# A change to a kernel

A Trainium2 kernel in Tile for eight cores. Each change is traced through the code before it is run; then its result is given, and at the end why.

## The inputs

From the reference program:

~~~python
D_MODEL = 1024
BATCH = 1
SEQ = 2048
DEPTH = 2
DEC_BATCH = 1
DEC_SEQ = 256
PAST_LEN = 128
N_MIXERS = 2
N_ATTN_LAYERS = (DEPTH + 1) // 2
N_FNET_LAYERS = DEPTH // 2
DA_HEADS = 8
DA_HEAD_DIM = D_MODEL // DA_HEADS // 2
DA_V_DIM = 2 * DA_HEAD_DIM
FN_GROUPS = 8
FN_GROUP_DIM = D_MODEL // FN_GROUPS
Q_BLOCK = 128
EPS = 1e-6
SUBLN_EPS = 1e-5
LAMBDA_STD = 0.1
kernel_name = "diffattn_fnet_interleaved_encoder"
_drawn_inputs = setup_float32
def setup_float32(seed: int = 0) -> dict:
    key = jax.random.key(0)
    ks = jax.random.split(key, 16)
    D = D_MODEL
    na, nf = N_ATTN_LAYERS, N_FNET_LAYERS
    nrm = jax.random.normal
    return {
        "x_prompt": nrm(ks[0], (BATCH, SEQ, D), jnp.float32),
        "x_sample": nrm(ks[1], (DEC_BATCH, DEC_SEQ, D), jnp.float32),
        "attn_norm": 1.0 + 0.01 * nrm(ks[2], (na, D), jnp.float32),
        "attn_w_in": nrm(ks[3], (na, D, 4 * D), jnp.float32) * D ** -0.5,
        "attn_lambda_q1": LAMBDA_STD * nrm(ks[4], (na, DA_HEAD_DIM), jnp.float32),
        "attn_lambda_k1": LAMBDA_STD * nrm(ks[5], (na, DA_HEAD_DIM), jnp.float32),
        "attn_lambda_q2": LAMBDA_STD * nrm(ks[6], (na, DA_HEAD_DIM), jnp.float32),
        "attn_lambda_k2": LAMBDA_STD * nrm(ks[7], (na, DA_HEAD_DIM), jnp.float32),
        "attn_subln": 1.0 + 0.01 * nrm(ks[8], (na, DA_V_DIM), jnp.float32),
        "attn_w_out": nrm(ks[9], (na, D, D), jnp.float32) * D ** -0.5,
        "fnet_norm": 1.0 + 0.01 * nrm(ks[10], (nf, D), jnp.float32),
        "fnet_w_in": nrm(ks[11], (nf, D, 2 * D), jnp.float32) * D ** -0.5,
        "fnet_w_out": nrm(ks[12], (nf, D, D), jnp.float32) * D ** -0.5,
        "final_norm": 1.0 + 0.01 * nrm(ks[13], (D,), jnp.float32),
    }
def setup_float32(seed=0):
    import zlib
    import numpy as np
    out = dict(_drawn_inputs(seed))
    spreads = {}
    factors = {'attn_norm': 5.878,
     'attn_lambda_k1': 3.78,
     'attn_lambda_q2': 3.988,
     'attn_subln': 8.0,
     'fnet_norm': 8.0,
     'final_norm': 5.483}
    for name, (base, spread) in spreads.items():
        noise = np.random.default_rng([zlib.crc32(name.encode()), seed]).standard_normal(out[name].shape)
        drawn = base * np.exp(spread * noise) if base else spread * noise
        out[name] = __import__('jax').numpy.asarray(drawn.astype(out[name].dtype))
    for name, factor in factors.items():
        out[name] = (out[name] * factor).astype(out[name].dtype)
    return out
def setup_inputs():
    return {k: jnp.asarray(v).astype(jnp.bfloat16) for k, v in setup_float32(0).items()}
~~~

## The kernel

This version passes the check below. Parts that the changes do not touch are left out, as marked.

~~~python
import numpy as np
import concourse.bass as bass
from concourse import mybir
from concourse.libnrt import PhysicalAddress
from concourse.replica_groups import logical_to_physical_core_id, get_dma_mask_from_physical
F32, F16, BF = mybir.dt.float32, mybir.dt.float16, mybir.dt.bfloat16
ALU = mybir.AluOpType
AF = mybir.ActivationFunctionType
GROUPS = [list(range(8))]
S = 2048
SS = 256
T = S + SS
D = 1024
KT = 8
OWN = 288
def input_shard_spec():
    return {}
def _tables():
# ... lines 19 to 31 left out
    sc = 8.0 / np.sqrt(256.0 * 128.0)
    ds = np.stack([np.cos(a2), -np.sin(a2)], 1) * sc
# ... lines 34 to 45 left out
def _body(tc, ins, outs):
# ... lines 47 to 50 left out
    PSUM = bass.MemoryType.PSUM
# ... lines 52 to 56 left out
        tc.add_manual_dep(dma.ins, inst.ins.name, mybir.DependencyInfo(mybir.DependencyClass.Sync, mybir.DependencyReason.DATA), reason=reason)
    def opened(outs_, sems):
        x = tc.collective(replica_groups=GROUPS, shared_outs=outs_, sems=sems)
        return x, x.__enter__()
    def a2a(cc, k, dst, src):
        inc = cc.remote_dma_broadcast_einops(dst[:], src[:], remote_sem=cc.sems[k], rearrange="R P S F -> S P R F")
        cc.wait_inc(cc.sems[k], inc, acquire=[dst[:]])
    with ExitStack() as es, nc.allow_non_contiguous_dma(reason="small loads"):
        per = es.enter_context(tc.sbuf_pool(name="per", bufs=1))
        att = es.enter_context(tc.sbuf_pool(name="att", bufs=1))
        ones_bf = per.tile([128, 128], BF, name="ones_bf")
# ... lines 68 to 74 left out
        idh = per.tile([128, 128], F16, name="idh")
        idb = per.tile([128, 128], BF, name="idb")
        qT = att.tile([128, T], F16, name="qT")
        kT = att.tile([128, T], F16, name="kT")
        V = att.tile([128, 18, 129], F16, name="V")
        zg = att.tile([128, 18, 128], F16, name="zg")
        bias = att.tile([128, 3968], F16, name="bias")
        xown = per.tile([128, KT, OWN], BF, name="xown")
        slope = per.tile([128, 1], F32, name="slope")
        neglam = per.tile([128, 1], F32, name="neglam")
        gsub = per.tile([128, 1], F32, name="gsub")
        gf = per.tile([128, KT], F32, name="gf")
        gab = per.tile([128, KT], BF, name="gab")
        gfb = per.tile([128, KT], BF, name="gfb")
        gsb = per.tile([128, 1], BF, name="gsb")
        lamv = per.tile([128, 4, 64], BF, name="lamv")
        rc = per.tile([128, 18], F32, name="rc")
        rch = per.tile([128, 18], F32, name="rch")
        rsS = per.tile([128, SS], F32, name="rsS")
        send1 = per.tile([128, 8, OWN], F16, name="send1")
        xw = es.enter_context(tc.sbuf_pool(name="xw", bufs=1))
        xT = xw.tile([128, KT, T], BF, name="xT")
        wg = xw.tile([128, KT, 4, 128], F16, name="wg")
        late = es.enter_context(tc.sbuf_pool(name="late", bufs=1, reuse_waits="tile"))
        wo = late.tile([128, KT, D], BF, name="wo")
        wo_src = ins["attn_w_out"][0].rearrange("(t p) c -> p t c", p=128)
        wi_src = ins["fnet_w_in"][0].rearrange("(t p) c -> p t c", p=128)
        with tc.tile_pool(name="aps", bufs=1, space=PSUM) as ap, tc.sbuf_pool(name="atw", bufs=1, reuse_waits="tile") as aw:
            big = lambda: ap.tile([128, 1024], F32, name="sp", bufs=3)
# ... lines 104 to 110 stand in the diff
            nc.gpsimd.dma_start(out=slope[:], in_=tb["slopes"][bass.ds(pid_g, 1), :, :].rearrange("a p o -> (a p) o"))
            nc.gpsimd.dma_start(out=gab[:], in_=ins["attn_norm"][0].rearrange("(t p) -> p t", p=128))
            for j in (1, 0):
                wbs[j] = load_w(nc.scalar, pid_a, j)
            for o, n in ((0, 256), (256, 256), (512, 512), (1024, 512), (1536, 512)):
                nc.sync.dma_start(out=xT[:, :, o:o + n], in_=xp[0, o:o + n, :], transpose=True)
            pid_s = nc.sync.partition_id()
            wbs[2] = load_w(nc.sync, pid_s, 2)
            nc.sync.dma_start(out=xT[:, :, 2048:2304], in_=xs[0], transpose=True)
            wbs[3] = load_w(nc.sync, pid_s, 3)
            for i, nm in enumerate(("attn_lambda_q1", "attn_lambda_k1", "attn_lambda_q2", "attn_lambda_k2")):
                nc.sync.dma_start(out=lamv[:, i, :], in_=ins[nm][0:1, :].to_broadcast([128, 64]))
# ... lines 123 to 125 left out
            bm = aw.tile([128, 2, 128], F16, name="bm", tag="y", bufs=2)
# ... lines 127 to 131 left out
            nc.gpsimd.memset(V[:, :, 128:129], 1.0)
            warm = aw.tile([128, 512], BF, name="warm", tag="sqj", bufs=2)
            nc.vector.memset(warm[:], 0.0)
            wp = bank()
# ... lines 136 to 139 left out
            qp0 = kq0[:, 512:1024]
            s4s = {}
            sss = {}
            def proj(out, j, o, n, ts=range(KT)):
                for t in ts:
                    nc.tensor.matmul(out, wg[:, t, j, :], xT[:, t, o:o + n], start=t == 0, stop=t == KT - 1)
            def fold_w(eng, j):
                eng.tensor_mul(wg[:, :, j, :], wbs[j][:], gab[:].unsqueeze(2).to_broadcast([128, KT, 128]))
            def squares(ci, o, n):
                sq = aw.tile([128, KT, 512], BF, name="sq", tag="sb", bufs=4)
                nc.vector.tensor_mul(sq[:, 0:4, :n], xT[:, 0:4, o:o + n], xT[:, 0:4, o:o + n])
                nc.scalar.activation(sq[:, 4:7, :n], xT[:, 4:7, o:o + n], AF.Square)
                nc.gpsimd.tensor_mul(sq[:, 7, :n], xT[:, 7, o:o + n], xT[:, 7, o:o + n])
                s4 = aw.tile([128, 4, 512], BF, name="s4", tag="pt", bufs=7)
                nc.vector.tensor_add(s4[:, :, :n], sq[:, 0:4, :n], sq[:, 4:8, :n])
                s4s[ci] = s4
            def stat(ci):
                ss = bank()
                for t in range(4):
                    nc.tensor.matmul(ss[:], ones_bf[:], s4s[ci][:, t, :], start=t == 0, stop=t == 3)
                sss[ci] = ss
            def rstd(cis):
                for ci in cis:
                    nc.scalar.activation(rs[:, 512 * ci:512 * ci + 512], sss[ci][:], AF.Ln, scale=1.0 / D, bias=epsx[:, 0:1])
                for ci in cis:
                    nc.scalar.activation(rs[:, 512 * ci:512 * ci + 512], rs[:, 512 * ci:512 * ci + 512], AF.Exp, scale=-0.5)
            def k_out(ci, ps, n=512, r=None):
                o = 512 * ci
                nc.vector.tensor_mul(kT[:, o:o + n], ps, rs[:, o:o + n] if r is None else r)
            def q_out(ci, ps, n=512, r=None):
                o = 512 * ci
                nc.vector.scalar_tensor_tensor(qT[:, o:o + n], ps, -1.0, rs[:, o:o + n] if r is None else r, op0=ALU.mult, op1=ALU.mult)
            def ln(ci):
                nc.scalar.activation(rs[:, 512 * ci:512 * ci + 512], sss[ci][:], AF.Ln, scale=1.0 / D, bias=epsx[:, 0:1])
            def ex(ci):
                nc.scalar.activation(rs[:, 512 * ci:512 * ci + 512], rs[:, 512 * ci:512 * ci + 512], AF.Exp, scale=-0.5)
# ... lines 176 to 180 left out
            squares(0, 0, 512)
            nc.vector.tensor_scalar(bias[:], bias[:], scalar1=slope[:, 0:1], scalar2=None, op0=ALU.mult)
            stat(0)
            squares(1, 512, 512)
# ... lines 185 to 187 left out
            squares(2, 1024, 512)
# ... lines 189 to 193 left out
            k_out(0, kp[0])
            q_out(0, qp0)
            k_out(1, kp[1])
            proj(kp[3], 1, 1536, 512)
            squares(3, 1536, 512)
            ln(2)
            def scores(t, c):
                sps = [big(), big()]
                for h in (0, 512):
                    for m in range(2):
                        k0 = c * 1024 + h
                        nc.tensor.matmul(sps[m][:, h:h + 512], qT[64 * m:64 * m + 64, t * 128:t * 128 + 128],
                                         kT[64 * m:64 * m + 64, k0:k0 + 512], start=True, stop=True)
                return sps
            sps00 = scores(0, 0)
            stat(3)
            ln(3)
# ... lines 211 to 219 stand in the diff
                    MX[t] = aw.tile([128, 2, 2], F32, name="mx", bufs=4)
                mx = MX[t]
                bo = 1920 - 128 * t + c * 1024
                nc.vector.tensor_tensor_reduce(
                    out=SB[t][m][:, c * 1024:c * 1024 + 1024], in0=sp[:], in1=bias[:, bo:bo + 1024], scale=0.125,
                    scalar=3e38 if c == 0 else mx[:, m, 0:1], op0=ALU.add, op1=ALU.min, accum_out=mx[:, m, c:c + 1])
            def softmax(t, m, split=1):
                p = aw.tile([128, 2048], F16, name="p", bufs=3)
                pt = aw.tile([128, 16, 128], F16, name="pt", bufs=7)
                n = 2048 // split
                for i in range(split):
                    nc.scalar.activation(p[:, n * i:n * i + n], SB[t][m][:, n * i:n * i + n], AF.Exp, scale=-1.0, bias=MX[t][:, m, 1:2])
                    nc.sync.dma_start_transpose(out=pt[:, 16 // split * i:16 // split * (i + 1), :], in_=p[:, n * i:n * i + n])
                PT[t, m] = pt
            events = {}
# ... lines 235 to 272 stand in the diff
                def u0():
                    dg = aw.tile([128, 2, 128], F32, name="dg", tag="sqj", bufs=2)
                    nc.gpsimd.tensor_mul(dg[:], idb[:].unsqueeze(1).to_broadcast([128, 2, 128]), rc[:, 16:18].unsqueeze(2).to_broadcast([128, 2, 128]))
                    hold["dg"] = dg
                def u1():
                    rp = bank((128, 256))
                    nc.tensor.matmul(rp[:], ones_f[:], hold["dg"][:].rearrange("p a b -> p (a b)"), start=True, stop=True)
                    nc.scalar.copy(rsS[:], rp[:])
# ... lines 281 to 293 stand in the diff
                    def f():
                        if m == 0 and k0 == 0:
                            OS[t] = bank((128, 2, 129))
                        for kb in range(k0, k0 + 8):
                            nc.tensor.matmul(OS[t][:, m, :], PT[t, m][:, kb, :], V[:, kb, :], start=kb == 0, stop=kb == 15)
                        if m == 1 and k0 == 8:
                            pv_done(t)
                    return f
# ... lines 302 to 315 stand in the diff
                zb = zg[:, g[0]:g[0] + n]
                def c1():
                    r = aw.tile([128, 4, 2], F32, name="r", bufs=2)
                    nc.vector.reciprocal(r[:, :n], O[:, :n, :, 128])
# ... lines 320 to 327 stand in the diff
                        nc.gpsimd.tensor_add(dd[:, :n], pr[:, :n, 0], pr[:, :n, 1])
                        nc.gpsimd.tensor_mul(pr[:, :n, 0], dd[:, :n], dd[:, :n])
                        hold["pr"] = pr
                    hold["dd"] = dd
                def c2():
                    dd = hold["dd"]
                    st = aw.tile([128, 4], F32, name="st", bufs=2)
                    rr = aw.tile([128, 4], F32, name="rr", bufs=2)
                    y = aw.tile([128, 4, 128], F16, name="y", bufs=2)
# ... lines 337 to 350 stand in the diff
                def c3():
# ... lines 352 to 362 stand in the diff
                else:
                    later(1, c1)
                    later(4, c2)
                    later(8, c3)
            def sample_scores():
                SB[16] = aw.tile([128, 2, 2, 256], F32, name="sbS", tag="sb", bufs=4)
                MX[16] = aw.tile([128, 2, 2], F32, name="mx", bufs=4)
                for t in (16, 17):
                    sp = big()
                    for m in range(2):
                        nc.tensor.matmul(sp[:, 512 * m:512 * m + 256], qT[64 * m:64 * m + 64, t * 128:t * 128 + 128],
                                         kT[64 * m:64 * m + 64, 2048:2304], start=True, stop=True)
                    for m in range(2):
                        bo = 1920 - 128 * (t - 16)
                        nc.vector.tensor_tensor_reduce(
                            out=SB[16][:, t - 16, m], in0=sp[:, 512 * m:512 * m + 256], in1=bias[:, bo:bo + 256], scale=0.125,
                            scalar=3e38, op0=ALU.add, op1=ALU.min, accum_out=MX[16][:, t - 16, m:m + 1])
            def sample_softmax():
                p = aw.tile([128, 2, 2, 256], F16, name="pS", tag="p", bufs=3)
                pt = aw.tile([128, 8, 128], F16, name="ptS", tag="pt", bufs=7)
                for t in range(2):
                    for m in range(2):
                        nc.scalar.activation(p[:, t, m], SB[16][:, t, m], AF.Exp, scale=-1.0, bias=MX[16][:, t, m:m + 1])
                nc.sync.dma_start_transpose(out=pt[:], in_=p[:].rearrange("p a b c -> p (a b c)"))
                PT[16] = pt
            def sample_pv_units():
                def mk(t):
                    def f():
                        OS[t] = bank((128, 2, 129))
                        for m in range(2):
                            for kb in range(2):
                                nc.tensor.matmul(OS[t][:, m, :], PT[16][:, 4 * (t - 16) + 2 * m + kb, :], V[:, 16 + kb, :], start=kb == 0, stop=kb == 1)
                        pv_done(t)
                    return f
# ... lines 397 to 403 stand in the diff
                    q.pop(0)()
            def lambdas():
                lj = aw.tile([128, 64], F32, name="lj", tag="sqj", bufs=2)
                ls = aw.tile([128, 2], F32, name="ls")
                for i in range(2):
                    nc.vector.tensor_tensor_reduce(out=lj[:], in0=lamv[:, 2 * i, :], in1=lamv[:, 2 * i + 1, :], scale=1.0, scalar=0.0,
                                                   op0=ALU.mult, op1=ALU.add, accum_out=ls[:, i:i + 1])
                nc.scalar.activation(ls[:], ls[:], AF.Exp)
                nc.vector.tensor_tensor(neglam[:], ls[:, 1:2], ls[:, 0:1], op=ALU.subtract)
                nc.vector.tensor_scalar(neglam[:], neglam[:], scalar1=-0.2, scalar2=None, op0=ALU.add)
            def prelude():
                sc = bank((128, 18))
                for b in range(16):
                    for t in range(4):
                        nc.tensor.matmul(sc[:, b:b + 1], s4s[b // 4][:, t, 128 * (b % 4):128 * (b % 4) + 128], ones_bf[:, 0:1], start=t == 0, stop=t == 3)
                columns(sc, 0, 16)
            def columns(sc, b0, nb):
                nc.vector.tensor_scalar(rc[:, b0:b0 + nb], sc[:, :nb], scalar1=1.0 / D, scalar2=1e-6, op0=ALU.mult, op1=ALU.add)
                nc.gpsimd.tensor_tensor(rc[:, b0:b0 + nb], rc[:, b0:b0 + nb], nhalf[:, 0:nb], op=ALU.pow)
                nc.gpsimd.tensor_scalar(rch[:, b0:b0 + nb], rc[:, b0:b0 + nb], scalar1=0.5, scalar2=None, op0=ALU.mult)
            def prelude_sample():
                sc = bank((128, 2))
                for b in range(2):
                    for t in range(4):
                        nc.tensor.matmul(sc[:, b:b + 1], s4s[4][:, t, 128 * b:128 * b + 128], ones_bf[:, 0:1], start=t == 0, stop=t == 3)
                columns(sc, 16, 2)
            fold_w(nc.vector, 2)
            wsteps = [(wo, wo_src, i, slice(0, D)) for i in range(KT)]
            for t in range(16):
                for s in range(2):
                    h = half[0]
                    sps = sps00 if h == 0 else scores(t, s)
                    for f in events.pop(h, ()):
                        f()
                    for m in range(2):
                        ttr(t, s, m, sps[m])
                    if h == 0:
                        prelude()
# ... lines 442 to 456 stand in the diff
                        lambdas()
                    if h == 19:
                        sample_scores()
                    if h == 16:
                        nc.gpsimd.tensor_copy(xown[:, :, 0:128], xT[:, :, bass.ds(pid_g * 128, 128)])
                        nc.gpsimd.tensor_copy(xown[:, :, 128:256], xT[:, :, bass.ds(pid_g * 128 + 1024, 128)])
                        nc.gpsimd.tensor_copy(xown[:, :, 256:288], xT[:, :, bass.ds(pid_g * 32 + 2048, 32)])
# ... lines 464 to 474 stand in the diff
                    else:
                        run(others, 2 if t < 3 or t in (5, 8) else 1)
# ... lines 477 to 484 stand in the diff
                        f()
                    run(pv_units(t)[2 * m:2 * m + 2], 2)
                    half[0] += 1
            recv1 = att.tile([128, 8, OWN], F16, name="recv1", tag="V")
            x1, c1 = opened([recv1[:]], 1)
            while events:
                for f in events.pop(half[0], ()):
                    f()
                half[0] += 1
            a2a(c1, 0, recv1, send1)
            x1.__exit__(None, None, None)
        _post(tc, ins, outs, es, locals())
def _post(tc, ins, outs, es, env):
    nc = tc.nc
    ENG = mybir.EngineType
    PSUM = bass.MemoryType.PSUM
    names = ("tb", "att", "xw", "late", "wo", "wi", "wi_src", "recv1", "xown", "gf", "ones_bf", "epsx", "nhalf", "idb", "after", "opened", "a2a")
    (tb, att, xw, late, wo, wi, wi_src, recv1, xown, gf, ones_bf, epsx, nhalf, idb, after, opened, a2a) = [env[k] for k in names]
    post = es.enter_context(tc.sbuf_pool(name="post", bufs=1, reuse_waits="tile"))
    dft = post.tile([128, 8, 4, 512], F16, name="dft")
    wf = post.tile([128, KT, D], BF, name="wf")
    csn = post.tile([128, 2, 256], F16, name="csn")
    ny = post.tile([128, 1], F16, name="ny")
    dsm = post.tile([128, 2, 2, 256], F16, name="dsm")
    m32 = post.tile([128, 128], F32, name="m32")
    x2 = post.tile([128, KT, OWN], F32, name="x2")
    x2p = post.tile([128, KT, OWN], BF, name="x2p")
    xg = xw.tile([128, KT, OWN], BF, name="xg", tag="wg")
    send2 = att.tile([128, 8, OWN], F16, name="send2", tag="qT")
    recv2 = att.tile([128, 8, OWN], F16, name="recv2", tag="kT")
# ... lines 515 to 521 stand in the diff
    x2c, c2 = opened([recv2[:]], 1)
    ss = b2()
    for c in range(KT):
        ps = b1()
        for h in range(KT):
            mm = nc.tensor.matmul(ps[:, :OWN], wo[:, h, c * 128:(c + 1) * 128], recv1[:, h, :], start=h == 0, stop=h == KT - 1)
        if c == 0:
# ... lines 529 to 532 left out
            for t in range(0, KT, 4):
                nc.sync.dma_start(out=wi[:, t:t + 4, D:2 * D], in_=wi_src[:, t:t + 4, D:2 * D])
# ... lines 535 to 537 left out
        nc.scalar.activation(xg[:, c, :], x2[:, c, :], AF.Copy, scale=gf[:, c:c + 1])
        sq = post.tile([128, OWN], BF, name="sq2", bufs=3)
        nc.scalar.activation(sq[:], x2[:, c, :], AF.Square)
        if c >= 1:
            nc.tensor.matmul(ss[:, :OWN], ones_bf[:], sqp[:], start=c == 1, stop=False)
        sqp = sq
        o, i = parity(x2p[:, c], x2[:, c])
        for two in range(2):
            nc.gpsimd.tensor_copy(o[:, two], i[:, two])
        nc.gpsimd.tensor_copy(x2p[:, c, 256:288], x2[:, c, 256:288])
# ... lines 548 to 550 left out
    def proj(c):
        ps = b1()
        for t in range(KT):
            mm = nc.tensor.matmul(ps[:, :OWN], wi[:, t, c * 128:(c + 1) * 128], xg[:, t, :], start=t == 0, stop=t == KT - 1)
        return ps, mm
    ups = []
    for g in range(8):
        ups.append(proj(g)[0])
        if g == 0:
            nc.tensor.matmul(ss[:, :OWN], ones_bf[:], sqp[:], start=False, stop=True)
            nc.scalar.activation(lnp[:], ss[:, :OWN], AF.Ln, scale=1.0 / D, bias=epsx[:, 0:1])
            nc.scalar.activation(r2[:], lnp[:], AF.Exp, scale=-0.5)
# ... lines 563 to 565 left out
    def zproj(g):
        ps, mm = proj(8 + g)
        zn = post.tile([128, OWN], F16, name="zn", bufs=3)
        nc.vector.tensor_mul(zn[:], ps[:, :OWN], r2[:])
        th = post.tile([128, OWN], F16, name="th", bufs=3)
        nc.scalar.activation(th[:], zn[:], AF.Tanh, scale=0.5)
        o, i = parity(sz[:, g], th)
        _, j = parity(sz[:, g], zn)
        nc.vector.scalar_tensor_tensor(o, i, 1.0, j, op0=ALU.add, op1=ALU.mult)
        nc.vector.scalar_tensor_tensor(sz[:, g, 256:288], th[:, 256:288], 1.0, zn[:, 256:288], op0=ALU.add, op1=ALU.mult)
    for g in range(3):
        zproj(g)
    s3e = post.tile([128, 8, 160], BF, name="s3e")
    s3o = post.tile([128, 8, 128], BF, name="s3o")
    r3e = post.tile([128, 8, 160], BF, name="r3e")
    r3o = post.tile([128, 8, 128], BF, name="r3o")
    XA = post.tile([128, 2, 8, 256], F16, name="XA")
    XS = post.tile([128, 2, 256], F16, name="XS")
    us = post.tile([128, 256], F16, name="us")
    q = post.tile([128, 2, 512], F32, name="q")
    x3c, c3 = opened([r3e[:], r3o[:]], 2)
    nc.gpsimd.tensor_copy(us[:].rearrange("p (r i) -> p r i", r=8), recv2[:, :, 256:288])
    def group_dft(f):
        for R in range(0, 8, 2):
            xa = b1((128, 2, 256))
            for i in range(2):
                mm = nc.tensor.matmul(xa[:, i, :], recv2[:, R + i, 0:128], csn[:, 0, :], start=True, stop=False, skip_group_check=True)
                nc.tensor.matmul(xa[:, i, :], recv2[:, R + i, 128:256], csn[:, f, :], start=False, stop=True, skip_group_check=True)
            if R % 4:
                nc.scalar.copy(XA[:, f, R:R + 2], xa[:])
# ... lines 596 to 598 left out
    def seq_dft(par, misc):
# ... lines 600 to 603 left out
        nc.scalar.copy(q[:, par, :], Q[:])
# ... lines 605 to 617 left out
    for h in range(2):
        dd = nc.sync.dma_start(out=wf[:, 4 * h:4 * h + 4, :], in_=ins["fnet_w_out"][0].rearrange("(t p) c -> p t c", p=128)[:, 4 * h:4 * h + 4, :])
        after(dd, mm, "after the second exchange")
    xa = b1((128, 2, 256))
    for f in range(2):
        nc.tensor.matmul(xa[:, f, :], us[:, 128 * f:128 * f + 128], csn[:, 0, :], start=True, stop=True, skip_group_check=True)
    nc.scalar.copy(XS[:], xa[:])
    zproj(3)
    misc = b1()
    n = 0
    for t in range(2):
        for j in range(2):
            nc.tensor.matmul(misc[:, 0:256], XS[:, t, 128 * j:128 * j + 128], dsm[:, t, j, :], start=n == 0, stop=n == 3)
            n += 1
    for R in range(8):
        nc.tensor.matmul(misc[:, 256:257], XA[:, 0, R, 0:128], ny[:], start=R == 0, stop=R == 7, skip_group_check=True)
# ... lines 634 to 649 stand in the diff
    nc.sync.dma_start(out=fg[:], in_=ins["final_norm"][None, :].to_broadcast([128, D]))
    fgS = post.tile([128, 256], BF, name="fgS")
# ... lines 652 to 661 stand in the diff
    sts = [post.tile([128, 3], F32, name="fst%d" % i) for i in range(3)]
    def final_mm(i):
# ... lines 664 to 680 stand in the diff
        pS[0] = ps
        for j in range(4):
            for c in range(2):
                nc.tensor.matmul(ps[32 * j:32 * j + 32, 128 * c:128 * c + 128], x2p[:, 2 * j + c, 256:288], idb[:], start=c == 0, stop=False,
                                 skip_group_check=True, tile_position=(0, 32 * j))
        for g in range(8):
            for j in range(4):
                nc.tensor.matmul(ps[32 * j:32 * j + 32, 0:256], gz[:, g, 256:288], wf[:, g, 256 * j:256 * j + 256], start=False, stop=g == 7,
                                 skip_group_check=True, tile_position=(0, 32 * j))
        junk = post.tile([128, 512], BF, name="junk", bufs=2)
        nc.scalar.activation(junk[:, 0:256], ps[:, 0:256], AF.Square, accum_out=sts[2][:, 0:1])
    def sample_norm():
        ps, st = pS[0], sts[2]
        nc.tensor.matmul(ps[:, 384:385], m32[:], st[:, 0:1], start=True, stop=True, skip_group_check=True)
# ... lines 695 to 705 stand in the diff
            phys = lambda r: logical_to_physical_core_id(arm.logical - rank + r, node)
# ... lines 707 to 718 stand in the diff
    gate(256, 32, r3e, 128)
    final_mm(0)
    sample_mm()
    gate(128, 128, r3o, 0)
    final_norm(0)
    send(0)
    sample_norm()
    send(1)
    final_mm(1)
    final_norm(1)
    send(2)
    x4c.__exit__(None, None, None)
    op = outs[0][0].rearrange("(h r i two) d -> two h i r d", h=2, r=8, two=2)
# ... lines 732 to 743 stand in the diff
~~~

## The check

Each version is built for the chip and then run in the instruction-level simulator with its race detector on. The run must end, and the outputs must be finite and agree with the reference within bounds. A version can fail by a data race, a semaphore race, a deadlock, NaN or inf, wrong values, a read of memory that it has not written, or a refusal by the build. The simulator fills memory that was never written with NaN and refuses most reads of bytes that still belong to an earlier tile. Tile gives a tile its slot at its first write; tiles of one tag take their slots in the order in which the code first writes them, while other ready work may be reordered; a deadlock over slots is found when the kernel is built. The race detector takes semaphore waits and drains, with what follows from them, as order. Queue order serves between TensorE's matmuls and transposes, except in the row-tile case below; on another engine it does not order a compute instruction's write after an earlier compute instruction's read, whatever the distance. It also counts as data races, when nothing orders them, two engines on one PSUM bank and 32-partition quadrant, reads included; two matmuls from different row tiles of one tiling mode into one bank and quadrant; and two Pool instructions in which different Q7 cores both read or both write the same 16 partitions, the cores being counted from each operand's start partition. A wait on an engine's compute instruction covers its earlier compute instructions. Most reads of SBUF or PSUM bytes last written under another tensor's name are refused, padding included.

## Change 1, to the kernel above

~~~diff
--- before.py
+++ after.py
@@ -104,7 +104,7 @@
             bank = lambda shape=(128, 512), dt=F32: ap.tile(list(shape), dt, name="ob", bufs=2)
             rs = aw.tile([128, S], F32, name="rs")
             def load_w(eng, pid, j):
-                wb = aw.tile([128, KT, 128], BF, name="wb%d" % j, tag="raw", bufs=3)
+                wb = aw.tile([128, KT, 128], BF, name="wb%d" % j, tag="ost", bufs=2)
                 eng.dma_start(out=wb[:], in_=w_in[0, :, bass.ds(pid * 128 + j * 1024, 128)].rearrange("(t p) c -> p t c", p=128))
                 return wb
             wbs = {}
@@ -211,9 +211,9 @@
             ex(2)
             ex(3)
             PT, OS, SB, MX, ost = {}, {}, {}, {}, {}
-            groups = [[0, 1, 2, 3], [4, 5, 6, 7], [8, 9, 10], [16, 17], [11], [12], [13], [14], [15]]
+            groups = [[0, 1, 2, 3], [4, 5, 6, 7], [8, 9, 10], [16, 17], [11, 12, 13], [14], [15]]
             group_of = {t: g for g in groups for t in g}
-            TAIL = (11, 12, 13, 14, 15)
+            TAIL = (11, 14, 15)
             def ttr(t, c, m, sp):
                 if t not in SB:
                     SB[t] = [aw.tile([128, 2048], F32, name="sb", bufs=4) for _ in range(2)]
@@ -235,38 +235,47 @@
             def later(n, f):
                 events.setdefault(half[0] + n, []).append(f)
             half = [0]
+            pend = []
+            def evac(f):
+                if 6 <= half[0] < 32:
+                    pend.append(f)
+                else:
+                    f()
             def vz_units(kind, blks):
                 hold = {}
                 nb, b0 = len(blks), blks[0]
                 j = 2 if kind == "v" else 3
                 def unit(i):
                     if i == 0:
-                        hold["ps"] = bank((128, 4, 128))
+                        hold["ps"] = bank((128, 2, 128))
                     b = blks[i]
                     for t in range(KT):
                         nc.tensor.matmul(hold["ps"][:, i, :], xT[:, t, b * 128:b * 128 + 128], wg[:, t, j, :], start=t == 0, stop=t == KT - 1)
                     if i == nb - 1:
-                        raw = aw.tile([128, 4, 128], F32, name="raw", bufs=3)
-                        nc.scalar.copy(raw[:, :nb], hold["ps"][:, :nb])
-                        sc = rc[:, b0:b0 + nb].unsqueeze(2).to_broadcast([128, nb, 128])
-                        if kind == "v":
-                            later(1, lambda: nc.gpsimd.tensor_mul(V[:, b0:b0 + nb, 0:128], raw[:, :nb], sc))
-                        else:
-                            th = aw.tile([128, 4, 128], F16, name="th", bufs=2)
-                            for k in range(nb):
-                                nc.scalar.activation(th[:, k], hold["ps"][:, k], AF.Tanh, scale=rch[:, b0 + k:b0 + k + 1])
-                            def rest():
-                                nc.gpsimd.tensor_mul(raw[:, :nb], raw[:, :nb], sc)
-                                nc.gpsimd.tensor_mul(th[:, :nb], th[:, :nb], raw[:, :nb])
-                                nc.gpsimd.tensor_add(zg[:, b0:b0 + nb], th[:, :nb], raw[:, :nb])
-                            later(1, rest)
+                        evac(drain)
+                def drain():
+                    ps = hold["ps"]
+                    raw = aw.tile([128, 2, 128], F32, name="raw", bufs=4)
+                    nc.scalar.copy(raw[:, :nb], ps[:, :nb])
+                    sc = rc[:, b0:b0 + nb].unsqueeze(2).to_broadcast([128, nb, 128])
+                    if kind == "v":
+                        later(1, lambda: nc.gpsimd.tensor_mul(V[:, b0:b0 + nb, 0:128], raw[:, :nb], sc))
+                    else:
+                        th = aw.tile([128, 2, 128], F16, name="th", bufs=3)
+                        for k in range(nb):
+                            nc.scalar.activation(th[:, k], ps[:, k], AF.Tanh, scale=rch[:, b0 + k:b0 + k + 1])
+                        def rest():
+                            nc.gpsimd.tensor_mul(raw[:, :nb], raw[:, :nb], sc)
+                            nc.gpsimd.tensor_mul(th[:, :nb], th[:, :nb], raw[:, :nb])
+                            nc.gpsimd.tensor_add(zg[:, b0:b0 + nb], th[:, :nb], raw[:, :nb])
+                        later(1, rest)
                 return lambda: [unit(i) for i in range(nb)]
             def q_units(ci):
                 def unit(h):
                     ps = bank((128, 256))
                     o = 512 * ci + 256 * h
                     proj(ps[:], 0, o, 256)
-                    nc.vector.scalar_tensor_tensor(qT[:, o:o + 256], ps[:], -1.0, rs[:, o:o + 256], op0=ALU.mult, op1=ALU.mult)
+                    evac(lambda: nc.vector.scalar_tensor_tensor(qT[:, o:o + 256], ps[:], -1.0, rs[:, o:o + 256], op0=ALU.mult, op1=ALU.mult))
                 return [lambda: unit(0), lambda: unit(1)]
             def sample_kq_units():
                 hold = {}
@@ -281,13 +290,13 @@
                 def u2():
                     ps = bank((128, 256))
                     proj(ps[:], 1, 2048, 256)
-                    k_out(4, ps[:], 256, rsS[:])
+                    evac(lambda: k_out(4, ps[:], 256, rsS[:]))
                 def u3():
                     ps = bank((128, 256))
                     proj(ps[:], 0, 2048, 256)
-                    q_out(4, ps[:], 256, rsS[:])
-                later(3, u0)
-                later(5, u1)
+                    evac(lambda: q_out(4, ps[:], 256, rsS[:]))
+                later(6, u0)
+                later(8, u1)
                 return [u2, u3]
             def pv_units(t):
                 def mk(m, k0):
@@ -302,14 +311,16 @@
                 return [mk(m, k0) for m in range(2) for k0 in (0, 8)]
             def pv_done(t):
                 g = group_of[t]
-                if t in TAIL:
+                if t in (14, 15):
                     group_done(g, OS[t][:].unsqueeze(1))
                     return
-                if t == g[0]:
-                    ost[g[0]] = aw.tile([128, 4, 2, 129], F32, name="ost", bufs=2)
-                nc.scalar.copy(ost[g[0]][:, t - g[0]], OS[t][:])
-                if t == g[-1]:
-                    group_done(g, ost[g[0]])
+                def drain():
+                    if t == g[0]:
+                        ost[g[0]] = aw.tile([128, 4, 2, 129], F32, name="ost", bufs=2)
+                    nc.scalar.copy(ost[g[0]][:, t - g[0]], OS[t][:])
+                    if t == g[-1]:
+                        group_done(g, ost[g[0]])
+                evac(drain)
             def group_done(g, O):
                 n = len(g)
                 hold = {}
@@ -320,8 +331,10 @@
                     nc.vector.tensor_scalar(r[:, :n, 1], r[:, :n, 1], scalar1=neglam[:, 0:1], scalar2=None, op0=ALU.mult)
                     dd = aw.tile([128, 4, 128], F32, name="dd", bufs=2)
                     if g[0] in TAIL:
-                        nc.vector.tensor_scalar(dd[:, 0], O[:, 0, 0, 0:128], scalar1=r[:, 0, 0:1], scalar2=None, op0=ALU.mult)
-                        nc.vector.scalar_tensor_tensor(dd[:, 0], O[:, 0, 1, 0:128], r[:, 0, 1:2], dd[:, 0], op0=ALU.mult, op1=ALU.add)
+                        for i in range(n):
+                            nc.vector.tensor_scalar(dd[:, i], O[:, i, 0, 0:128], scalar1=r[:, i, 0:1], scalar2=None, op0=ALU.mult)
+                        for i in range(n):
+                            nc.vector.scalar_tensor_tensor(dd[:, i], O[:, i, 1, 0:128], r[:, i, 1:2], dd[:, i], op0=ALU.mult, op1=ALU.add)
                     else:
                         pr = aw.tile([128, 4, 2, 128], F32, name="pr", bufs=1)
                         nc.gpsimd.tensor_mul(pr[:, :n], O[:, :n, :, 0:128], r[:, :n].unsqueeze(3).to_broadcast([128, n, 2, 128]))
@@ -337,14 +350,16 @@
                     hold["y"] = y
                     if g[0] in TAIL:
                         sqj = aw.tile([128, 128], F32, name="sqj", bufs=2)
-                        nc.vector.tensor_tensor_reduce(out=sqj[:], in0=dd[:, 0], in1=dd[:, 0], scale=1.0 / 128, scalar=1e-5,
-                                                       op0=ALU.mult, op1=ALU.add, accum_out=st[:, 0:1])
+                        for i in range(n):
+                            nc.vector.tensor_tensor_reduce(out=sqj[:], in0=dd[:, i], in1=dd[:, i], scale=1.0 / 128, scalar=1e-5,
+                                                           op0=ALU.mult, op1=ALU.add, accum_out=st[:, i:i + 1])
                     else:
                         nc.vector.tensor_reduce(st[:, :n], hold["pr"][:, :n, 0], axis=mybir.AxisListType.X, op=ALU.add)
                         nc.vector.tensor_scalar(st[:, :n], st[:, :n], scalar1=1.0 / 128, scalar2=1e-5, op0=ALU.mult, op1=ALU.add)
                     nc.gpsimd.tensor_tensor(rr[:, :n], st[:, :n], nhalf[:, :n], op=ALU.pow)
                     if g[0] in TAIL:
-                        nc.vector.scalar_tensor_tensor(y[:, 0], dd[:, 0], rr[:, 0:1], zb[:, 0], op0=ALU.mult, op1=ALU.mult)
+                        for i in range(n):
+                            nc.vector.scalar_tensor_tensor(y[:, i], dd[:, i], rr[:, i:i + 1], zb[:, i], op0=ALU.mult, op1=ALU.mult)
                     else:
                         nc.gpsimd.tensor_mul(dd[:, :n], dd[:, :n], rr[:, :n].unsqueeze(2).to_broadcast([128, n, 128]))
                         nc.gpsimd.tensor_mul(y[:, :n], dd[:, :n], zb)
@@ -352,11 +367,13 @@
                     yp = bank((128, 4, 128), F16)
                     for i in range(n):
                         nc.tensor.transpose(yp[:, i], hold["y"][:, i], idh[:])
-                    if g[0] >= 16:
-                        nc.scalar.activation(send1[:, :, 256:288], yp[:, 0:2].rearrange("p a (b c) -> p (a b) c", c=32), AF.Copy, scale=gsub[:, 0:1])
-                    else:
-                        half, r0 = (0, g[0]) if g[0] < 8 else (128, g[0] - 8)
-                        nc.scalar.activation(send1[:, r0:r0 + n, half:half + 128], yp[:, :n], AF.Copy, scale=gsub[:, 0:1])
+                    def drain():
+                        if g[0] >= 16:
+                            nc.scalar.activation(send1[:, :, 256:288], yp[:, 0:2].rearrange("p a (b c) -> p (a b) c", c=32), AF.Copy, scale=gsub[:, 0:1])
+                        else:
+                            half_, r0 = (0, g[0]) if g[0] < 8 else (128, g[0] - 8)
+                            nc.scalar.activation(send1[:, r0:r0 + n, half_:half_ + 128], yp[:, :n], AF.Copy, scale=gsub[:, 0:1])
+                    evac(drain)
                 if g[0] in TAIL:
                     later(1, lambda: (c1(), c2()))
                     later(2, c3)
@@ -397,7 +414,7 @@
                 return [mk(16), mk(17)]
             vu = [vz_units("v", [b, b + 1]) for b in range(0, 18, 2)]
             zu = [vz_units("z", [b, b + 1]) for b in range(0, 18, 2)]
-            others = vu + q_units(1) + zu[0:2] + sample_kq_units() + q_units(2) + zu[2:4] + q_units(3) + zu[4:6] + zu[8:9] + zu[6:8]
+            others = vu + q_units(1) + zu[0:2] + q_units(2) + sample_kq_units() + zu[2:4] + q_units(3) + zu[4:6] + zu[8:9] + zu[6:8]
             pvq = []
             def run(q, k):
                 for _ in range(min(k, len(q))):
@@ -442,15 +459,19 @@
                         k_out(2, kp[2])
                         k_out(3, kp[3])
                         run(others, 3)
-                        squares(4, 2048, 256)
                         nc.gpsimd.tensor_copy(idb[:], idh[:])
                         fold_w(nc.gpsimd, 3)
                         nc.gpsimd.tensor_copy(gf[:], gfb[:])
                         nc.gpsimd.tensor_scalar(gsub[:], gsb[:], scalar1=0.4, scalar2=None, op0=ALU.mult)
-                    if h == 1:
+                    if h == 2:
+                        squares(4, 2048, 256)
+                    if h == 4:
                         prelude_sample()
                     if t > 0:
                         softmax(t - 1, s)
+                    late_, pend[:] = pend[:], []
+                    for f in late_:
+                        f()
                     if h == 21:
                         sample_softmax()
                     if h == 3:
@@ -464,11 +485,11 @@
                     if s and t >= 2 and wsteps:
                         tl, src, i, cols = wsteps.pop(0)
                         nc.sync.dma_start(out=tl[:, i, cols], in_=src[:, i, cols])
-                    if h == 28:
+                    if h == 29:
                         assert not others
                         wi = xw.tile([128, KT, 2 * D], BF, name="wi", tag="xT")
-                    if h >= 28:
-                        i = 2 * (h - 28)
+                    if h in (29, 30):
+                        i = 2 * (h - 29)
                         nc.sync.dma_start(out=wi[:, i:i + 2, 0:D], in_=wi_src[:, i:i + 2, 0:D])
                     if t >= 3 and s == 0:
                         run(pv_units(t - 3), 4)
@@ -477,8 +498,13 @@
                     if h == 23:
                         run(sample_pv_units(), 2)
                     half[0] += 1
+            for f in pend:
+                f()
+            half[0] = 32
             softmax(15, 0, 2)
             softmax(15, 1, 2)
+            for i in (4, 6):
+                nc.sync.dma_start(out=wi[:, i:i + 2, 0:D], in_=wi_src[:, i:i + 2, 0:D])
             for t, ms in ((13, (0, 1)), (14, (0, 1)), (15, (0, 1))):
                 for m in ms:
                     for f in events.pop(half[0], ()):
@@ -515,7 +541,7 @@
     sz = att.tile([128, 8, OWN], F16, name="sz", tag="zg")
     pp = es.enter_context(tc.tile_pool(name="pps", bufs=1, space=PSUM))
     b1 = lambda shape=(128, 512): pp.tile(list(shape), F32, name="b1", bufs=4)
-    b2 = lambda: pp.tile([128, D], F32, name="b2", bufs=2)
+    b2 = lambda: pp.tile([128, 512], F32, name="b2", bufs=4)
     def parity(dst, src):
         return (dst[:, 0:256].rearrange("p (two h i) -> p two h i", two=2, h=2),
                 src[:, 0:256].rearrange("p (h i two) -> p two h i", h=2, two=2))
@@ -634,16 +660,17 @@
     nc.scalar.copy(s3e[:, :, 128:160], misc[:, 0:256].rearrange("p (r i) -> p r i", r=8))
     seq_dft(0, misc)
     a2a(c3, 0, r3e, s3e)
+    for g in range(4, 8):
+        zproj(g)
     group_dft(1)
     seq_dft(1, None)
     a2a(c3, 1, r3o, s3o)
     x3c.__exit__(None, None, None)
-    for g in range(4, 8):
-        zproj(g)
     gz = att.tile([128, 8, OWN], BF, name="gz", tag="qT")
     Y = att.tile([128, 2, D], BF, name="Y", tag="bias")
     YS = post.tile([128, 256], BF, name="YS")
-    G = [late.tile([128, 8, D], BF, name="G0", tag="wo"), xw.tile([128, 8, D], BF, name="G1", tag="xT")]
+    wbuf = late.tile([128, 8, D], BF, name="wbuf", tag="wo")
+    xbuf = xw.tile([128, 8, D], BF, name="xbuf", tag="xT")
     GS = post.tile([128, 8, 256], BF, name="GS")
     fins = []
     fg = post.tile([128, D], BF, name="fg")
@@ -652,10 +679,10 @@
     for j in range(4):
         nc.sync.dma_start(out=fgS[32 * j:32 * j + 32, :], in_=ins["final_norm"][None, 256 * j:256 * j + 256].to_broadcast([32, 256]))
     def residual(i):
-        ps = b2()
+        pair = [b2(), b2()]
         for c in range(KT):
-            nc.tensor.matmul(ps[:, c * 128:(c + 1) * 128], x2p[:, c, 128 * i:128 * i + 128], idb[:], start=c % 4 == 0, stop=False, skip_group_check=True)
-        fins.append(ps)
+            nc.tensor.matmul(pair[c // 4][:, c % 4 * 128:c % 4 * 128 + 128], x2p[:, c, 128 * i:128 * i + 128], idb[:], start=c % 4 == 0, stop=False, skip_group_check=True)
+        fins.append(pair)
     def gate(lo, n, r3, c0):
         for h in range(2):
             nc.vector.tensor_mul(gz[:, 4 * h:4 * h + 4, lo:lo + n], r3[:, 4 * h:4 * h + 4, c0:c0 + n], sz[:, 4 * h:4 * h + 4, lo:lo + n])
@@ -664,17 +691,17 @@
         ps = fins[i]
         for h in range(2):
             for g in range(8):
-                nc.tensor.matmul(ps[:, h * 512:h * 512 + 512], gz[:, g, 128 * i:128 * i + 128], wf[:, g, h * 512:h * 512 + 512],
+                nc.tensor.matmul(ps[h][:], gz[:, g, 128 * i:128 * i + 128], wf[:, g, h * 512:h * 512 + 512],
                                  start=False, stop=g == 7, skip_group_check=True)
             junk = post.tile([128, 512], BF, name="junk", bufs=2)
-            nc.scalar.activation(junk[:], ps[:, h * 512:h * 512 + 512], AF.Square, accum_out=sts[i][:, h:h + 1])
+            nc.scalar.activation(junk[:], ps[h][:], AF.Square, accum_out=sts[i][:, h:h + 1])
     def final_norm(i):
         ps, st = fins[i], sts[i]
         nc.vector.tensor_add(st[:, 0:1], st[:, 0:1], st[:, 1:2])
         nc.vector.tensor_scalar(st[:, 0:1], st[:, 0:1], scalar1=1.0 / D, scalar2=1e-6, op0=ALU.mult, op1=ALU.add)
         nc.gpsimd.tensor_tensor(st[:, 2:3], st[:, 0:1], nhalf[:, 0:1], op=ALU.pow)
         for h in range(2):
-            nc.vector.scalar_tensor_tensor(Y[:, i, 512 * h:512 * h + 512], ps[:, 512 * h:512 * h + 512], st[:, 2:3], fg[:, 512 * h:512 * h + 512], op0=ALU.mult, op1=ALU.mult)
+            nc.vector.scalar_tensor_tensor(Y[:, i, 512 * h:512 * h + 512], ps[h][:], st[:, 2:3], fg[:, 512 * h:512 * h + 512], op0=ALU.mult, op1=ALU.mult)
     pS = [None]
     def sample_mm():
         ps = b1()
@@ -695,11 +722,11 @@
         nc.vector.tensor_scalar(st[:, 1:2], ps[:, 384:385], scalar1=1e-6, scalar2=None, op0=ALU.add)
         nc.gpsimd.tensor_tensor(st[:, 2:3], st[:, 1:2], nhalf[:, 0:1], op=ALU.pow)
         nc.vector.scalar_tensor_tensor(YS[:], ps[:, 0:256], st[:, 2:3], fgS[:], op0=ALU.mult, op1=ALU.mult)
-    whole = [G[0], GS, G[1]]
-    srcs = [Y[:, 0, :], YS[:], Y[:, 1, :]]
-    dsts = [lambda r: G[0][:, r, :], lambda r: GS[:, r, :], lambda r: G[1][:, r, :]]
-    x4c, c4 = opened([w[:] for w in whole], 3)
+    parts = [(Y[:, 0, :], wbuf), (YS[:], GS), (Y[:, 1, :], xbuf)]
+    whole = [wbuf, GS, xbuf]
+    x4c, c4 = opened([w[:] for w in whole], 6)
     def send(k):
+        src, G = parts[k]
         for arm in tc.SwitchCoreId([ENG.Pool], n=128):
             rank = arm.logical % 8
             node = int(arm) // 128
@@ -707,12 +734,13 @@
             if rank != 0:
                 dst = phys(0)
                 pa = PhysicalAddress.from_phys(dst, node_id=node)
-                c4.remote_dma(dsts[k](rank), srcs[k], remote_sem=c4.sems[k], pid=pa.pnc, routing_id=pa.rid,
+                c4.remote_dma(G[:, rank, :], src, remote_sem=c4.sems[2 * k + rank // 4], pid=pa.pnc, routing_id=pa.rid,
                               dma_engine_mask=get_dma_mask_from_physical(arm.pa.phys, dst))
             else:
                 if k == 0:
                     c4.wait_entry_barrier(synchronizes=[w[:] for w in whole])
-                c4.wait_inc(c4.sems[k], sum(bin(get_dma_mask_from_physical(phys(r), arm.pa.phys)).count("1") for r in range(1, 8)), acquire=[whole[k][:]])
+                for i, rs_ in enumerate((range(1, 4), range(4, 8))):
+                    c4.wait_inc(c4.sems[2 * k + i], sum(bin(get_dma_mask_from_physical(phys(r), arm.pa.phys)).count("1") for r in rs_), acquire=[G[:, rs_[0]:rs_[-1] + 1, :]])
     residual(0)
     residual(1)
     gate(0, 128, r3e, 0)
@@ -732,12 +760,13 @@
     osm = outs[1][0].rearrange("(r t) (j c) -> j t r c", r=8, j=4)
     with tc.If(nc.sync.partition_id() == 0):
         for k in range(3):
-            if k == 1:
-                for j in range(4):
-                    nc.sync.dma_start(out=osm[j, :, 0, :], in_=YS[32 * j:32 * j + 32, :])
-                    nc.sync.dma_start(out=osm[j, :, 1:8, :], in_=GS[32 * j:32 * j + 32, 1:8, :])
-            else:
-                i = k // 2
-                for h in range(2):
-                    nc.sync.dma_start(out=op[i, h, :, 0, :], in_=Y[64 * h:64 * h + 64, i, :])
-                    nc.sync.dma_start(out=op[i, h, :, 1:8, :], in_=G[i][64 * h:64 * h + 64, 1:8, :])
+            src, G = parts[k]
+            for r0, r1 in ((0, 1), (1, 4), (4, 8)):
+                if k == 1:
+                    for j in range(4):
+                        v = slice(32 * j, 32 * j + 32)
+                        nc.sync.dma_start(out=osm[j, :, r0:r1, :], in_=G[v, r0:r1, :] if r0 else YS[v].unsqueeze(1))
+                else:
+                    for h in range(2):
+                        v = slice(64 * h, 64 * h + 64)
+                        nc.sync.dma_start(out=op[k // 2, h, :, r0:r1, :], in_=G[v, r0:r1, :] if r0 else Y[v, k // 2, :].unsqueeze(1))
~~~

### Trace

1. Hunks in order.
 - `load_w`: the four `wb` tiles move from tag `raw` (3 slots) to `ost` (2 slots).
 - `groups`/`TAIL`: tiles 11, 12, 13 become one group through `ost`; 14 and 15 stay direct.
 - `pend`/`evac`: PSUM evacuations are put off while `6 <= half[0] < 32`. `vz_units` gets `raw` [128,2,128] with 4 slots and `th` with 3. `q_units`, `u2`, `u3`, `pv_done` and `c3` use `evac`; `u0`/`u1` go from 3/5 to 6/8.
 - `c1`/`c2`: the tail branches loop over n.
 - `others`: `q_units(2)` comes before `sample_kq_units()`.
 - Main loop: `squares(4, ...)` goes from h 0 to h 2, `prelude_sample()` from h 1 to h 4; a `pend` drain comes after `softmax`; `wi` starts at h 29, with two loads after the loop.
 - `_post`: `b2` becomes [128,512] with 4 slots; `zproj(4..7)` moves up; the final gather gets six semaphores, `parts` and split stores.

2. `load_w`. First writes run in order j = 1, 0, 2, 3 on two `ost` slots, so `wbs[2]` waits for the fold of 1 and `wbs[3]` for the fold of 0. Could the sync queue close a cycle? `fold_w` reads `wbs[j]`, loaded on the scalar queue for j = 1, 0, and `gab`, loaded on the gpsimd queue. Neither sits behind the `wbs[2]` load on the sync queue. The fold calls for 0 and 1 are in lines left out. Nothing printed makes them need something later on the sync queue.

3. `ost` slots. pv of tile t runs at h = 2(t+3) up to t = 12.
 - Group [0..3] first writes `ost` at h 7; group [4..7] at h 15.
 - Group [8,9,10] writes at h 23, when group 0's `c1` (h 14) is long emitted.
 - Group [16,17] is issued at h 23 and drained at h 24; group 4's `c1` is at h 22.
 - Group [11,12,13] drains first at h 29; group 8's last drain is at h 27 and its `c1` at h 28.
 Every earlier reader is emitted before the reuse, so the two slots suffice.

4. The `others` list is run by hand, since evacuations and statistics have moved. It holds 9 `vu`, 2 q1, 2 zu, 2 q2, `u2`, `u3`, 2 zu, 2 q3, 2 zu, zu8, 2 zu: 26 units. The calls are `run(others, 3)` inside `if h == 0`, then `run(others, 2 if t < 3 or t in (5, 8) else 1)` whenever `t >= 3 and s == 0` is false.
 - h 0: 3 + 2, units 1 to 5.
 - h 1: units 6, 7.
 - h 2: units 8, 9.
 - h 3: units 10, 11 (q1). h 4: 12, 13. h 5: 14, 15 (q2).
 - h 7: unit 16 (`u2`); h 9: unit 17 (`u3`); h 11: 18, 19; h 13: 20; h 15: 21; h 17: 22, 23; h 19, 21, 23: 24, 25, 26.
 All 26 are gone at h 23, which agrees with `assert not others` at h 29.

5. Does a deferred write come after its first reader in code? `u2` at h 7 drains at h 8 and reads `rsS`. `u1` is an event of h 8, and events run before `late_`, so `rsS` is written first. q2 ends at h 5, undeferred. q3 units at h 13 and 15 drain at h 14 and 16; its first reader is `scores(12, 0)` at h 24. `sample_scores` is at h 19, after `u3` drains at h 10. These hold.

6. `rc[:, 16:18]` is the other thing moved. Its only printed writer is `columns(sc, 16, 2)` in `prelude_sample()`, now under `if h == 4:`. `prelude()` writes `columns(sc, 0, 16)` only. Printed readers are `u0` (h 6), the unit for V blocks 16 and 17, and the zu8 unit (h 19).
 The V unit is `vu[8]`, from `range(0, 18, 2)` at b = 16, which is unit 9: it runs at h 2. There `half[0]` is 2, so `evac(drain)` calls `drain` at once. That sets `sc = rc[:, b0:b0 + nb]`, which is `rc[:, 16:18]`, and does `later(1, lambda: nc.gpsimd.tensor_mul(V[:, b0:b0 + nb, 0:128], raw[:, :nb], sc))`. The event key is 3.

7. Does anything delay that event to h 4 or later? At h 3 the loop does `for f in events.pop(h, ()): f()` right after the scores. The multiply is therefore emitted at h 3, one half before `prelude_sample()`. Before the change `prelude_sample()` stood at h 1, ahead of the read. Tile tracks dependencies through the access history of instructions already traced, so the h 3 read cannot be made to wait for a write traced at h 4; the later write is only held behind the read. `rc` is a `per` tile with one buffer and `name="rc"`; columns 16 and 17 (8 bytes per partition) have no printed write before h 3. Some lines are left out, but the printed lines show `columns` as the writer. So the multiply reads never-written bytes, which the simulator holds as NaN.

8. PSUM `ob`, two slots. Does a deferred drain need a later bank? The `drain` bodies read their own bank and take `raw`, `th` or `ost`, so ACT, DVE or Pool can free the bank while TensorE waits. At h 8, `u2`'s bank and `rp` are the two live ones, and both have readers.

9. `c1`/`c2` for [11,12,13]: `O` is the `ost` tile, and i in 0..2 was copied by `ost[g[0]][:, t - g[0]]`. `r`, `st`, `rr` and `y` have 4 rows, so n = 3 fits. Tile 13's pv runs after the loop, where `half[0] = 32` makes `evac` immediate. `c3` writes `send1[:, 3:6, 128:256]`, the same places as before.

10. `wi` on tag `xT`: the last `xT` readers in `others` are at h 23 and the `xown` copies are at h 16, both before h 29. Loads at i = 0, 2 in the loop and 4, 6 after it cover all eight rows.

11. `_post`. `b2` at 2 KiB with 4 slots is 4 banks, beside 4 of `b1`: eight in all, the size of PSUM. `ss` takes one and the two residual pairs four, so the last first write waits for `ss`, whose reader, the Ln, is emitted far earlier. Final gather: `sems[2 * k + rank // 4]` gives ranks 1 to 3 to the even index and 4 to 7 to the odd, and the waits sum over those ranges and acquire `G[:, 1:4]` and `G[:, 4:8]`. The stores split at the same rows, and row 0 comes from `Y` or `YS`. These agree.

12. Weighing. The tags, banks and semaphores printed hold together. The read at step 7 follows from trace order, so it happens on every schedule, early in the attention loop and before any later check. The forecast is a read of memory that was never written.

Verdict before the run: it reads memory that it has not written, or goes out of bounds (chance of passing: 6 in 100).

### Result

The version deadlocked.

~~~text
concourse.bass_interp.DeadlockException: Deadlock detected!
Tile sq_556 (needed by I-559, InstTensorTensor from kernel.py::152) is waiting for a slot of tag 'sb' of pool 'atw' (bufs=4); all of that tag's slots are held by sb_318, sb_319, sb_551, sb_552.
Tile ob_625 (needed by I-626, InstMatmult from kernel.py::145) is waiting for a slot of tag 'ob' (without tag= or offset=, a tile's tag is its name) of pool 'aps' (bufs=2); all of that tag's slots are held by ob_566, ob_585.
If the tiles on a line above must be live at the same time, raise bufs= for their tag or give some of them another tag.
Core 0, ins I-561, InstTensorTensor from kernel.py::154 deadlocked waiting for instruction I-558, InstActivation from kernel.py::151 to complete in instruction I-561
Core 0, ins I-561, InstTensorTensor from kernel.py::154 deadlocked waiting for instruction I-557, InstTensorTensor from kernel.py::150 to complete in instruction I-561
Core 0, ins I-561, InstTensorTensor from kernel.py::154 deadlocked waiting for instruction I-559, InstTensorTensor from kernel.py::152 to complete in instruction I-561
Core 0, ins I-564, InstActivation from kernel.py::231 deadlocked waiting for instruction I-558, InstActivation from kernel.py::151 to start in instruction I-564
Core 0, ins I-565, InstDmaTransposeAnt from kernel.py::232 deadlocked waiting for instruction I-564, InstActivation from kernel.py::231 to complete in instruction I-565
Core 0, ins I-565, InstDmaTransposeAnt from kernel.py::232 deadlocked waiting for instruction I-561, InstTensorTensor from kernel.py::154 to start in instruction I-565
Core 0, ins I-584, InstTensorCopy from kernel.py::259 deadlocked waiting for instruction I-564, InstActivation from kernel.py::231 to start in instruction I-584
Core 0, ins I-603, InstTensorCopy from kernel.py::259 deadlocked waiting for instruction I-584, InstTensorCopy from kernel.py::259 to start in instruction I-603
[cut]
~~~

## Trying a fix

Tag `sb` has four slots. At h 2 `ttr(1, 0, m, ...)` has filled the last two (sb_551, sb_552); sb_318 and sb_319 are `SB[0]`, first released by `softmax(0, 0)`. The moved `squares(4, 2048, 256)` needs sq_556 before that call. Its ACT Square I-558 needs this slot, while the releasing Exp I-564 queues behind it on ACT: a cycle. Copies I-584 and I-603 queue behind I-564, so ob_566 and ob_585 stay held and ob_625 waits. The message is cut. Steps 6 and 7 also hold: `vu[8]` reads `rc[:, 16:18]` at h 3, ahead of `prelude_sample()` at h 4. A repair must place the squares after `softmax(0, 0)` and the statistics before the h 3 events. The end of h 2's softmax block satisfies both and keeps the squares at h 2.

~~~diff
--- before.py
+++ after.py
@@ -464,10 +464,9 @@
                         nc.gpsimd.tensor_copy(gf[:], gfb[:])
                         nc.gpsimd.tensor_scalar(gsub[:], gsb[:], scalar1=0.4, scalar2=None, op0=ALU.mult)
+                    if t > 0:
+                        softmax(t - 1, s)
                     if h == 2:
                         squares(4, 2048, 256)
-                    if h == 4:
                         prelude_sample()
-                    if t > 0:
-                        softmax(t - 1, s)
                     late_, pend[:] = pend[:], []
                     for f in late_:
~~~

The Exp now precedes the Square on ACT and frees `SB[0][0]` for `sq`. `SB[2]` at h 4 can take the `sq` slot and that of `SB[0][1]`, released at h 3. The two sample columns are written before their first reader. The `ob` bank of `prelude_sample()` waits only on work already emitted. The remaining risk is a later fault the deadlock hid, in the deferred evacuations with two `ob` banks or in the six-semaphore gather. Chance of passing: 66 in 100.

The patched version passed the check.

The patched version passed the check (it was not run on a chip), so both moves together suffice. The wait over `sb` is cured; the move of the statistics was not tested alone. "A repair must place the squares after `softmax(0, 0)`" is too strong: their old place at h 0, or another tag, would also do, and `vu[8]` could run later. The squares stay at h 2; the delay of `prelude_sample()` to h 4 is given up.

## Why change 1 failed

Rule: Tile assigns a slot at first write, and the tiles of one tag are first written in code order (the check's description). Where an engine's order is fixed, as `tc.manual_schedule` fixes it for this kernel's body, a tile whose slot is freed only by an instruction queued behind its own user can never start. Before the change, `squares(4, 2048, 256)` at h 0 found only the two score tiles held, with the readers of the earlier squares written before it.

The second fault, found in the trace, has its own rule: a read is ordered only behind writes already traced. Before the change `prelude_sample()` at h 1 came ahead of the multiply at h 3.

On a chip. The build stops while the instructions are being ordered, so no program exists and nothing reaches a chip.

The trace in hindsight. No step visited tag `sb` at h 2. Step 1 listed "`squares(4, ...)` goes from h 0 to h 2", but of the two calls that hunk moves, only `prelude_sample()` was followed. Slots were counted for `ost` in step 3 and banks in step 8, so the moved slot demand went uncounted. Step 12's "The tags, banks and semaphores printed hold together" is therefore false. Step 8 is also wrong to name Pool among the engines that can free a bank: GpSimd cannot access PSUM, and the printed drains read their banks on ACT and DVE only.

Steps 6 and 7 stand in the printed code, provided that no left-out line writes `rc[:, 16:18]` earlier. That fault was never reached, since the build stopped first. The patched version lacks it: `prelude_sample()` is written at h 2, ahead of the h 3 event.

To carry over. When a call that allocates from a shared tag moves to another loop trip, count that tag's live tiles at the new place, and, where no slot is free, check that the reader which frees one neither queues behind the call's instructions nor depends on them.
